# A change to a kernel

A Trainium2 kernel in Tile for eight cores. Each change is traced through the code before it is run; then its result is given, and at the end why.

## The inputs

From the reference program:

~~~python
D_MODEL = 1024
BATCH = 1
SEQ = 128
DEPTH = 2
DEC_BATCH = 1
DEC_SEQ = 512
PAST_LEN = 128
GRID_W = 64
MIX_WIDTH = D_MODEL
A_WIDTH = MIX_WIDTH // 2
A_HEADS = 4
A_DV = A_WIDTH // A_HEADS
A_DK = A_DV
QK = A_HEADS * A_DK
CONV_K = 3
DELTA_CHUNK = 64
B_WIDTH = MIX_WIDTH // 4
B_GROUPS = 4
B_GC = B_WIDTH // B_GROUPS
SGU_CHUNK = 128
C_WIDTH = MIX_WIDTH - A_WIDTH - B_WIDTH
POOL_WINDOWS = (2, 4, 8, 16)
C_GC = C_WIDTH // len(POOL_WINDOWS)
IN_SPLITS = (QK, QK, A_WIDTH, A_WIDTH, 2 * A_HEADS, 2 * A_HEADS, B_WIDTH, B_WIDTH, C_WIDTH)
IN_COLS = sum(IN_SPLITS)
FF_HIDDEN = ((8 * D_MODEL // 3 + 255) // 256) * 256
N_MOD = 6
EPS = 1e-6
kernel_name = 'hybrid_delta_sgu_pool_dit_step'
_first_inputs = setup_float32
_narrow_inputs = setup_float32
~~~

The reference program's inputs, by name, type and shape, before any split over the cores:

~~~text
x_prompt: bfloat16 [1, 128, 1024]
x_sample: bfloat16 [1, 512, 1024]
state_delta: bfloat16 [1, 2, 2, 4, 128, 128]
c: bfloat16 [1, 1024]
c_ctx: bfloat16 [1024]
w_in: bfloat16 [2, 1024, 2832]
conv_w: bfloat16 [2, 3, 1536]
a_log: bfloat16 [2, 2, 4]
dt_bias: bfloat16 [2, 2, 4]
delta_norm_g: bfloat16 [2, 128]
sgu_norm_g: bfloat16 [2, 256]
w_spatial: bfloat16 [2, 4, 128, 128]
b_spatial: bfloat16 [2, 4, 128]
w_pool: bfloat16 [2, 4, 64, 64]
pool_scale: bfloat16 [2, 256]
w_out: bfloat16 [2, 1024, 1024]
norm1_g: bfloat16 [2, 1024]
norm2_g: bfloat16 [2, 1024]
w_mod: bfloat16 [2, 1024, 6144]
b_mod: bfloat16 [2, 6144]
w_gu: bfloat16 [2, 1024, 5632]
w_down: bfloat16 [2, 2816, 1024]
norm_f: bfloat16 [1024]
~~~

## The kernel

This version passes the check below. Parts that the changes do not touch are left out, as marked.

~~~python
import numpy as np
import ml_dtypes
from concourse import mybir, bass
BF = mybir.dt.bfloat16
F32 = mybir.dt.float32
AF = mybir.ActivationFunctionType
ALU = mybir.AluOpType
AX = mybir.AxisListType
# ... lines 9 to 14 stand in the diff
def input_shard_spec():
    a8 = ("core_a", "core_b", "hbm")
    hd = ("core_a", "core_b")
    return {
        "x_prompt": (None, a8, None),
        "x_sample": (None, a8, None),
        "state_delta": (None, None, "hbm", hd, None, None),
        "w_down": (None, a8, None),
        "w_spatial": (None, hd, None, None),
# ... lines 24 to 32 left out
def _consts():
# ... lines 34 to 44 left out
    for g, win in enumerate((2, 4, 8, 16)):
        for which, seg in enumerate((64, 128)):
            for t in range(128):
                s0 = (t // seg) * seg
                p = t - s0
                lo = min(max(p - win // 2, 0), seg)
                hi = min(max(p + win - win // 2, 0), seg)
                pool[g, s0 + lo:s0 + hi, which * 128 + t] += 1.0 / (hi - lo)
# ... lines 53 to 60 left out
def kernel(tc, ins, outs):
    nc = tc.nc
    V, A, G, T, SP = nc.vector, nc.scalar, nc.gpsimd, nc.tensor, nc.sync
# ... lines 64 to 74 left out
    ds = bass.ds
    from contextlib import ExitStack
    with ExitStack() as es:
        P = es.enter_context(tc.sbuf_pool(name="persist", bufs=1))
        W2 = es.enter_context(tc.sbuf_pool(name="work", bufs=2))
        W1 = es.enter_context(tc.sbuf_pool(name="work1", bufs=1))
# ... lines 81 to 83 left out
        def big(nm):
            return PB.tile([128, 1024], F32, name=nm, tag="big")
        def sm(nm):
            return PS.tile([128, 512], F32, name=nm, tag="sm")
        def pt(shape, dt, nm, tag=None):
            return P.tile(shape, dt, name=nm, tag=tag or nm)
        def regs(eng):
            p = eng.partition_id()
            return eng.snap(p), eng.snap(p // 2), eng.snap(p % 2)
        pid, hh, hf = regs(SP)
# ... lines 94 to 99 stand in the diff
        tri = cd[:, 0:128]
        mneg = cd[:, 128:256]
        nm1 = cd[:, 256:384]
        def nml(l):
            return cd[:, 384 + (l - 1) * 64:384 + l * 64]
        poolm = pt([128, 256], BF, "poolm")
        per = pt([128, 4], F32, "per")
        pec = pt([128, 256], F32, "pec")
        dm = pt([128, 2], F32, "dm")
# ... lines 109 to 114 left out
        s0 = pt([128, 2, 128], BF, "s0")
# ... lines 116 to 118 left out
        def act(*a, **kw):
            return chained(lambda: A.activation(*a, **kw))
# ... lines 121 to 128 left out
        def expset():
            chained(lambda: A.preload_act_table_set("natural_log_exp_and_others"))
        def siluset():
            chained(lambda: A.preload_act_table_set("silu_and_others"))
        SP.dma_start(out=stA[0:8, :], in_=ins["c"][0].rearrange("(a b) -> a b", b=128))
        SP.dma_start(out=stA[8:16, :], in_=ins["c_ctx"][:].rearrange("(a b) -> a b", b=128))
        A.dma_start(out=Iw[:], in_=id_d[:, :])
        A.dma_start(out=xl[0:64, :], in_=ins["x_sample"][0])
        A.dma_start(out=xl[64:80, :], in_=ins["x_prompt"][0])
        A.dma_start(out=pec[:], in_=col_d[:, :])
        def load_mod(l, j, gate=None):
# ... lines 140 to 143 left out
            SP.dma_start(out=dst[:], in_=wv[j][:, :, ds(pid * 128, 128)])
            return dst
        bmv = ins["b_mod"][:, :].rearrange("l (j b p) -> (l j) b p", b=8, p=128)
        SP.dma_start(out=stA[16:28, :], in_=bmv[:, ds(pid, 1), :].rearrange("a b p -> a (b p)"))
        G.dma_start(out=stA[28:30, :], in_=ins["norm1_g"][:, :])
        G.dma_start(out=stA[30:32, :], in_=ins["norm2_g"][:, :])
        wm_sc = load_mod(0, 1)
        wm_sh = load_mod(0, 0)
        SP.dma_start(out=per[:], in_=row_d[ds(pid, 1), :, :].rearrange("a p n -> (a p) n"))
        V.memset(stB[:], 1.0)
        cwv = ins["conv_w"][:, :, :].rearrange("l t (c h n) -> (l t) c h n", c=3, h=4)
        for c in range(3):
            SP.dma_start(out=stB[8 + c * 6:14 + c * 6, :], in_=cwv[:, c, ds(hh, 1), :].rearrange("a b n -> a (b n)"))
        SP.dma_start(out=dm[:], in_=dir_d[ds(hf, 1), :, :].rearrange("a p n -> (a p) n"))
        JJ = pt([128, 2, 128], BF, "JJ")
        G.dma_start(out=cd[:], in_=cdir_d[:, :])
        G.dma_start(out=adt[:, 0:2], in_=ins["a_log"][:, :, :].flatten().partition_broadcast(128))
        G.dma_start(out=adt[:, 2:4], in_=ins["dt_bias"][:, :, :].flatten().partition_broadcast(128))
        G.dma_start(out=stB[0:8, :], in_=ins["norm_f"][:].rearrange("(a b) -> a b", b=128))
        G.dma_start(out=stB[26:28, :], in_=ins["delta_norm_g"][:, :])
        G.dma_start(out=stB[28:30, 32:64], in_=ins["pool_scale"][:, :])
        G.dma_start(out=stB[28:30, 96:128], in_=ins["pool_scale"][:, :])
        G.dma_start(out=stB[30:32, :], in_=ins["b_spatial"][:, 0, :])
# ... lines 167 to 169 left out
        V.memset(epc[:], EPS)
        epo = pt([128, 1], F32, "epo")
        V.memset(epo[:], EPS * EPS * 128)
        def wi_load(w, l, which):
# ... lines 174 to 182 left out
            for o, n, c in cols:
                SP.dma_start(out=w[:, :, o:o + n], in_=wv[:, :, c:c + n] if isinstance(c, int) else wv[:, :, ds(c, n)])
# ... lines 185 to 228 left out
        pm = sm("pm0")
# ... lines 230 to 268 left out
        def send(nm, hh_):
            XA = [(pt([128, 4, 512], BF, f"XS{i}{nm}", f"XS{i}"), pt([128, 4, 128], BF, f"XP{i}{nm}", f"XP{i}")) for i in range(2)]
            aps = [[t[:] for t in x] for x in XA]
            with tc.collective(replica_groups=GRP, shared_outs=aps[0] + aps[1], sems=2) as cc:
                incs = []
                for i in range(2):
                    incs.append(sum(cc.remote_dma_broadcast_einops(r8k(XA[i][j]), hh_[i][j][:], remote_sem=cc.sems[i], repeat="R p k f -> S p k R f") for j in range(2)))
# ... lines 276 to 304 left out
        def r8(ap):
            return ap.rearrange("p (r n) -> p r n", r=8)
        def proj(ps, w, c0, c1, XA_, ks=range(8)):
# ... lines 308 to 314 left out
        ep = pt([128, 8, 3, 80], BF, "ep")
        ysd = pt([128, 5, 128], BF, "ysd")
# ... lines 317 to 333 left out
        pv = pt([128, 32], F32, "pv")
# ... lines 335 to 354 left out
        def gate_w(l, w):
            g_ = pt([128, 8, 2], BF, f"gw{l}", "gw")
            v_ = w[:, :, 512:528].rearrange("p k (g i) -> p k g i", i=8)[:, :, :, ds(gi, 1)].rearrange("p k g i -> p k (g i)")
# ... lines 358 to 368 left out
        G.tensor_copy(gate[:], XA[1][1][:, 0, 0:1])
        def after(dst):
            G.tensor_copy(dst, gate[0:dst.shape[0], :])
# ... lines 372 to 376 left out
        G.dma_start(out=sng[:], in_=ins["sgu_norm_g"][:, :].flatten().partition_broadcast(128))
        G.dma_start(out=wsp[:], in_=ins["w_spatial"][:, 0].rearrange("l t s -> t l s"))
        G.dma_start(out=wpl[:], in_=ins["w_pool"][:, 0].rearrange("l c d -> c l d"))
        G.dma_start(out=s0[:], in_=ins["state_delta"][0, :, 0, 0].rearrange("l k e -> k l e"))
        def load_wo(l):
# ... lines 382 to 386 left out
            for d_ in range(2):
                for i_, r0 in enumerate((512, 768)):
                    o_ = d_ * 64 + i_ * 32
                    SP.dma_start(out=b_[o_:o_ + 32], in_=wov[r0:r0 + 256, :].rearrange("(h d p) n -> d p h n", d=2, p=32)[d_])
            SP.dma_start(out=a_[:], in_=wov[0:512, :].rearrange("(r p) n -> p r n", p=128))
            return a_, b_
        def load_ff(l):
            gv = ins["w_gu"][l].rearrange("(k p) n -> p k n", p=128)
            g_ = pt([128, 8, 704], BF, f"wg{l}", "wg")
            d_ = pt([128, 3, 1024], BF, f"wd{l}", "wd")
            after(g_[:, 0, 0:1])
            after(g_[:, 0, 352:353])
            after(d_[:, 0, 0:1])
            after(d_[0:96, 2, 0:1])
            SP.dma_start(out=g_[:, :, 0:352], in_=gv[:, :, ds(pid * 352, 352)])
            SP.dma_start(out=g_[:, :, 352:704], in_=gv[:, :, ds(2816 + pid * 352, 352)])
            SP.dma_start(out=d_[:, 0:2, :], in_=ins["w_down"][l][0:256, :].rearrange("(k p) n -> p k n", p=128))
            SP.dma_start(out=d_[0:96, 2, :], in_=ins["w_down"][l][256:352, :])
            return g_, d_
        def late_consts():
            diags(1)
            sgh = pt([128, 64], F32, "sgh")
            V.tensor_scalar(sgh[:], sng[:], 0.5, None, ALU.mult)
            bsh = pt([128, 2], F32, "bsh")
            V.tensor_scalar(bsh[:], pv[:, 30:32], 0.5, None, ALU.mult)
            pws = sm("pws")
            for l in range(2):
                T.matmul(pws[:, l * 128:(l + 1) * 128], lhsT=wsp[:, l, :], rhs=I, start=True, stop=True)
            wsT = pt([128, 2, 128], BF, "wsT")
            V.tensor_copy(wsT[:], pws[:, 0:256].rearrange("p (l n) -> p l n", l=2))
            wp2 = pt([64, 2, 128], BF, "wp2")
            V.memset(wp2[:], 0.0)
            for d_ in range(2):
                V.tensor_scalar(wp2[:, :, d_ * 64 + 32:d_ * 64 + 64], wpl[:], dm[0:64, d_:d_ + 1], None, ALU.mult)
            return sgh, bsh, wsT, wp2
# ... lines 422 to 427 left out
        GR = ((0, 3), (3, 5))
        a2a = dict(rearrange="R p S f -> S p R f")
        gather = dict(repeat="R p f -> S p R f")
        def mods(l, pm, o):
            modmm(pm, o * 2, slabs[l * 4 + o])
        def mods_out(l, pm):
            n, b0 = (4, 0) if l == 0 else (6, 4)
            m = pt([128, n, 2], F32, f"ml{l}")
            V.tensor_tensor(m[:], pm[:, 0:2 * n].rearrange("p (a s) -> p a s", s=2), mb_[:, b0:b0 + n].unsqueeze(2).to_broadcast([128, n, 2]), ALU.add)
            V.tensor_tensor(m[:], m[:], mg_[:, b0:b0 + n].unsqueeze(2).to_broadcast([128, n, 2]), ALU.mult)
            ML_ = pt([128, 8, 2 * n], F32, f"ML{l}")
            return ML_[:], m[:].rearrange("p a b -> p (a b)"), gather
        def mixer(l, w, gw, XA_):
# ... lines 441 to 446 stand in the diff
            def sel_a(c, ps, parts=(0, 1)):
                if c not in qts:
                    qts[c] = W2.tile([128, 640], BF, name="qt", tag="qt")
                for i in parts:
                    o, n = ((0, 512), (512, 128))[i]
                    A.activation(qts[c][:, o:o + n], ps[:, o:o + n], AF.Identity, scale=dm[:, 0:1])
            def sel_v(c, ps, parts=(0, 1)):
                for i in parts:
                    if i == 0:
                        V.scalar_tensor_tensor(qf[c][:, 1:513], ps[:, 511::-1], dm[:, 1:2], qts[c][:, 0:512], ALU.mult, ALU.add)
                    else:
                        V.scalar_tensor_tensor(qf[c][:, 515:643], ps[:, 639:511:-1], dm[:, 1:2], qts[c][:, 512:640], ALU.mult, ALU.add)
            def conv_feat(c, pc, tps=range(3)):
                for tp_ in tps:
                    D = dg[:, l * 9 + c * 3 + tp_, :]
                    T.matmul(pc[:, 0:512], lhsT=D, rhs=qf[c][:, tp_:tp_ + 512], start=(tp_ == 0), stop=(tp_ == 2))
                    T.matmul(pc[:, 512:640], lhsT=D, rhs=qf[c][:, 514 + tp_:514 + tp_ + 128], start=(tp_ == 0), stop=(tp_ == 2))
            def conv_tok(c, pc, t):
                o = t * 128 if t < 4 else 514
                for tp_ in range(3):
                    T.matmul(pc[:, t * 128:(t + 1) * 128], lhsT=qf[c][:, o + tp_:o + tp_ + 128], rhs=dg[:, l * 9 + c * 3 + tp_, :],
                             start=(tp_ == 0), stop=(tp_ == 2))
            def pj(ps, c, k0, k1):
                proj(ps, w, c * 128, c * 128 + 128, XA_, range(k0, k1))
# ... lines 471 to 476 stand in the diff
            sel_v(1, psk, (0,))
            sel_a(1, psk, (1,))
            pgt = sm("pgt")
            for t in range(5):
                for k in range(8):
                    T.matmul(pgt[:, t * 2:t * 2 + 2], lhsT=lhx(t, k), rhs=gw[:, k, :], start=(k == 0), stop=(k == 7))
            gt = W2.tile([128, 2, 5], F32, name="gt", tag="gt")
            V.tensor_tensor(gt[:], pgt[:, 0:10].rearrange("p (t g) -> p g t", g=2), dtb[:, l, :].unsqueeze(2).to_broadcast([128, 2, 5]), ALU.add)
            ab = W2.tile([128, 2, 5], F32, name="ab", tag="ab")
            V.scalar_tensor_tensor(ab[:], gt[:], -1.0, gt[:], ALU.mult, ALU.max)
            sel_v(1, psk, (1,))
            act(ab[:], ab[:], AF.Exp, scale=-1.0)
            act(ab[:], ab[:], AF.Ln, bias=1.0)
            siluset()
            psq = big("psq")
            pj(psq, 0, 0, 5)
            V.scalar_tensor_tensor(ab[:], gt[:], 0.0, ab[:], ALU.max, ALU.add)
            V.tensor_tensor(ab[:], ab[:], cfc[:, l, :].unsqueeze(2).to_broadcast([128, 2, 5]), ALU.mult)
            hl_ = W2.tile([128, 2, 2, 5], BF, name="hl", tag="hl")
            V.tensor_copy(hl_[:, 0], ab[:])
            V.tensor_tensor(hl_[:, 1], ab[:], hl_[:, 0], ALU.subtract)
            pc = big("pcf")
            conv_feat(1, pc)
            kc = pt([128, 640], BF, "kc")
            act(kc[:], pc[:, 0:640], AF.Silu)
            expset()
            hlv = hl_[:].rearrange("p h c t -> p (h c) t")
            pgf = sm("pgf")
            for t0, t1 in ((0, 4), (4, 5)):
                for r_ in range(2):
                    sl = hlv[:, :, t0:t1]
                    T.matmul(pgf[:, 0:20].rearrange("p (a t) -> p a t", t=5)[:, :, t0:t1], lhsT=JJ[:, r_, :], rhs=sl[:, :, ::-1] if r_ else sl,
                             start=(r_ == 0), stop=(r_ == 1))
            gf4 = pgf[:, 0:20].rearrange("p (h c t) -> p h c t", h=2, c=2)
            ghl = W2.tile([128, 2, 5], BF, name="ghl", tag="ghl")
            V.tensor_copy(ghl[:], gf4[:, :, 1, :])
            lb = W2.tile([128, 2, 5], F32, name="lb", tag="lb")
            V.tensor_copy(lb[:], gf4[:, :, 0, :])
            V.tensor_tensor(lb[:, 0], lb[:, 0], lb[:, 1], ALU.add)
            pj(psq, 0, 5, 8)
            pgc = sm("pgc")
# ... lines 518 to 521 left out
            gcs = W2.tile([128, 2, 5], F32, name="gcs", tag="gcs")
            V.tensor_copy(gcs[:], pgc[:, 0:10].rearrange("p (a t) -> p a t", t=5))
            ex = W2.tile([128, 3, 5], F32, name="ex", tag="ex")
            V.tensor_tensor(ex[:, 1, :], gcs[:, 1], gcs[:, 0], ALU.subtract)
            sqk = W1.tile([128, 640], BF, name="sqk", tag="sqk")
            V.tensor_tensor(sqk[:], kc[:], kc[:], ALU.mult)
            qraw = W1.tile([128, 640], BF, name="qraw", tag="qraw")
            V.tensor_copy(qraw[:], psq[:, 0:640])
            pEs = [sm("pEA"), sm("pEB")]
# ... lines 531 to 534 left out
            def decay_mm(g):
                u0, u1 = GR[g]
                T.matmul(u5(pEs[g][:, 0:(u1 - u0) * 128]), lhsT=I, rhs=mneg.unsqueeze(1).to_broadcast([128, u1 - u0, 128]), start=True, stop=False)
                for u in range(u0, u1):
                    for hl in range(2):
                        T.matmul(cu(pEs, u), lhsT=ghl[:, hl, u:u + 1].to_broadcast([128, 128]), rhs=tri, start=False, stop=(hl == 1 and u == u1 - 1))
            decay_mm(0)
            pn = sm("pn")
# ... lines 543 to 545 left out
            pkT = big("pkT")
            for t in range(5):
                T.matmul(pkT[:, t * 128:(t + 1) * 128], lhsT=kc[:, t * 128:(t + 1) * 128], rhs=I, start=True, stop=True)
            lnn = W2.tile([128, 5], F32, name="lnn", tag="lnn")
            lcj = W2.tile([128, 2, 5], F32, name="lcj", tag="lcj")
            act(lnn[:], pn[:, 0:5], AF.Ln, bias=epc[:, 0:1])
            V.tensor_tensor(lcj[:, 0], lb[:, 0, :], lnn[:], ALU.subtract)
            V.tensor_tensor(lcj[:, 1], lcj[:, 0], gcs[:, 0], ALU.subtract)
            V.tensor_tensor(ex[:, 1, :], ex[:, 1, :], lcj[:, 0], ALU.add)
            dec = pt([128, 5, 128], BF, "dec")
            for t in range(5):
                act(dec[:, t, :], cu(pEs, t), AF.Exp, bias=lcj[:, 1, t:t + 1])
            ktm = pt([128, 5, 128], BF, "ktm")
            V.tensor_copy(ktm[:], u5(pkT[:, 0:640]))
            pkk = [sm("pkA"), sm("pkB")]
# ... lines 561 to 563 left out
            psv = big("psv")
            pj(psv, 2, 0, 3)
            pG = sm("pG")
            for u in range(4):
                for hl in range(2):
                    T.matmul(pG[:, u * 128:(u + 1) * 128], lhsT=ghl[:, hl, u:u + 1].to_broadcast([128, 128]), rhs=tri, start=(hl == 0), stop=(hl == 1))
            act(ex[:, 0, :], gcs[:, 0], AF.Exp)
            act(ex[:, 1, :], ex[:, 1, :], AF.Exp)
            act(ex[:, 2, :], gcs[:, 1], AF.Exp)
            rn0 = W2.tile([128, 5], F32, name="rn0", tag="rn0")
            act(rn0[:], lnn[:], AF.Exp, scale=0.5)
            eg = pt([128, 512], BF, "eg")
            act(eg[:], pG[:], AF.Exp)
            siluset()
            X = pt([128, 5, 128], BF, "X")
            U = pt([128, 5, 128], BF, "U")
            TT = pt([128, 5, 128], BF, "TT")
            for g, (u0, u1) in enumerate(GR):
                V.tensor_tensor(U[:, u0:u1], u5(pkk[g][:, 0:(u1 - u0) * 128]), dec[:, u0:u1], ALU.mult)
            for u0, u1 in GR:
                V.tensor_tensor(X[:, u0:u1], U[:, u0:u1], nm1.unsqueeze(1).to_broadcast([128, u1 - u0, 128]), ALU.mult)
            pj(psv, 2, 3, 6)
            tA = [sm("tA"), sm("tB")]
            for g, (u0, u1) in enumerate(GR):
                for t in range(u0, u1):
                    T.matmul(cu(tA, t), lhsT=X[:, t, :], rhs=I, start=True, stop=False)
                    T.matmul(cu(tA, t), lhsT=I, rhs=I, start=False, stop=True)
            pj(psv, 2, 6, 8)
            for g, (u0, u1) in enumerate(GR):
                V.tensor_copy(TT[:, u0:u1], u5(tA[g][:, 0:(u1 - u0) * 128]))
            for g, (u0, u1) in enumerate(GR):
                V.tensor_tensor(X[:, u0:u1], X[:, u0:u1], I.unsqueeze(1).to_broadcast([128, u1 - u0, 128]), ALU.add)
            Kt = pt([128, 4, 128], BF, "Kt")
            kd = pt([128, 5, 128], BF, "kd")
            G.tensor_tensor(Kt[:], ktm[:, 0:4, :], ex[:, 0, 0:4].unsqueeze(2).to_broadcast([128, 4, 128]), ALU.mult)
            G.tensor_tensor(kd[:], ktm[:], ex[:, 1, :].unsqueeze(2).to_broadcast([128, 5, 128]), ALU.mult)
            for o, n, f0, f1 in ((1, 512, 511, None), (515, 128, 639, 511)):
                q0 = W1.tile([128, n], BF, name=f"q0{n}", tag=f"q0{n}")
                G.tensor_scalar(q0[:], qraw[:, o - 1 if n == 512 else 512:640 if n == 128 else 512], dm[:, 0:1], None, ALU.mult)
                q1 = W1.tile([128, n], BF, name=f"q1{n}", tag=f"q1{n}")
                G.tensor_scalar(q1[:], qraw[:, f0:f1:-1], dm[:, 1:2], None, ALU.mult)
                G.tensor_tensor(qf[0][:, o:o + n], q0[:], q1[:], ALU.add)
            res = {}
            g1 = W1.tile([128, 5, 96], F32, name="g1", tag="g1")
            th = W1.tile([128, 5, 96], F32, name="th", tag="th")
            s2 = W1.tile([128, 5, 64], F32, name="s2", tag="s2")
            gl = pt([128, 5, 96], F32, "gl")
            vn = W1.tile([128, 5, 32], BF, name="vn", tag="vn")
            vtm0 = pt([128, 5, 128], BF, "vtm0")
            vtm = pt([128, 5, 128], BF, "vtm")
            Am = pt([128, 3, 128], BF, "Am")
            def tk(t):
                o = t * 160 if t < 3 else 512 + (t - 3) * 160
                return res["ptk"][:, o:o + 160]
            def tok(t, k0, k1):
                if t == 0 and k0 == 0:
                    res["ptk"] = big("ptk")
                for k in range(k0, k1):
                    T.matmul(tk(t), lhsT=lhx(t, k), rhs=w[:, k, 528:688], start=(k == 0), stop=(k == 7))
            def tok_out(t0, t1):
                o = t0 * 160 if t0 < 3 else 512 + (t0 - 3) * 160
                A.copy(tm[:, t0:t1, :], res["ptk"][:, o:o + (t1 - t0) * 160].rearrange("p (t c) -> p t c", c=160))
            def v_conv(t):
                if t == 0:
                    res["pcv"] = big("pcv")
                conv_tok(2, res["pcv"], t)
            def v_silu():
                act(vtm0[:], u5(res["pcv"][:, 0:640]), AF.Silu)
                G.tensor_tensor(vtm[:], vtm0[:], rn0[:].unsqueeze(2).to_broadcast([128, 5, 128]), ALU.mult)
            def selv(i):
                o, n = ((0, 256), (256, 256), (512, 128))[i]
                if i < 2:
                    V.scalar_tensor_tensor(qf[2][:, 1 + o:1 + o + n], psv[:, 511 - o:(511 - o - n if o == 0 else None):-1], dm[:, 1:2], qts[2][:, o:o + n], ALU.mult, ALU.add)
                else:
                    sel_v(2, psv, (1,))
            def gelu_sq(t0, t1):
                A.activation(g1[:, t0:t1], tm[:, t0:t1, 0:96], AF.Square, scale=0.044715 ** 0.5)
            def gelu_arg(t0, t1):
                V.scalar_tensor_tensor(g1[:, t0:t1], g1[:, t0:t1], 1.0, tm[:, t0:t1, 0:96], ALU.add, ALU.mult)
            def gelu_tanh(t0, t1):
                act(th[:, t0:t1], g1[:, t0:t1], AF.Tanh, scale=0.7978845608028654)
            def gelu_out(t0, t1):
# ... lines 646 to 657 stand in the diff
                res["ppb"] = ppb
            def cross_mm():
                res["pA"] = sm("pA")
                for t in range(3):
                    T.matmul(res["pA"][:, t * 128:(t + 1) * 128], lhsT=kc[:, (t + 1) * 128:(t + 2) * 128], rhs=kc[:, t * 128:(t + 1) * 128], start=True, stop=True)
            def cross_out():
# ... lines 664 to 675 stand in the diff
                    f()
            def hcs(tl, b, sel, u0, u1):
                return tl[:, u0:u1].rearrange("p u (g two b) -> p u g two b", two=2, b=b)[:, :, :, sel, :]
            def hc1(tl, u, b, sel):
                return tl[:, u, :].rearrange("p (g two b) -> p g two b", two=2, b=b)[:, :, sel, :]
            for lv in range(1, 7):
                b = 1 << lv
                ng = 64 // b
                h_ = Hn[lv - 1]
                def pvw(ps, g, o):
                    u0, u1 = GR[g]
                    return ps[:, o:o + (u1 - u0) * 64].rearrange("p (u g b) -> p u g b", u=u1 - u0, b=b)
# ... lines 688 to 691 left out
                for g, (u0, u1) in enumerate(GR):
                    for u in range(u0, u1):
                        T.matmul(pv1(tA[g], g, 0, u), lhsT=U[:, u, :], rhs=hc1(TT, u, b, 0), start=True, stop=True)
                    V.tensor_tensor(hcs(h_, b, 0, u0, u1), pvw(tA[g], g, 0),
                                    nml(lv).rearrange("p (g b) -> p g b", b=b).unsqueeze(1).to_broadcast([128, u1 - u0, ng, b]), ALU.mult)
                    if lv < 6:
                        pT2.append(sm("pT2"))
                        T.matmul(pvw(pT2[g], g, 0), lhsT=I, rhs=hcs(TT, b, 0, u0, u1), start=True, stop=True)
                run(f1, lv)
                run(d1, lv)
                for g, (u0, u1) in enumerate(GR):
                    if lv < 6:
                        for u in range(u0, u1):
                            T.matmul(pv1(pT2[g], g, 0, u), lhsT=X[:, u, :], rhs=hc1(h_, u, b, 0), start=False, stop=True, skip_group_check=True)
                        A.copy(hcs(TT, b, 0, u0, u1), pvw(pT2[g], g, 0))
                    for u in range(u0, u1):
                        T.matmul(pv1(tA[g], g, 192, u), lhsT=h_[:, u, :], rhs=hc1(X, u, b, 1), start=True, stop=True)
                    V.tensor_tensor(hcs(X, b, 1, u0, u1), hcs(X, b, 1, u0, u1), pvw(tA[g], g, 192), ALU.add)
                run(e, lv)
                run(d2, lv)
                run(f2, lv)
                if lv == 5:
                    cross_mm()
# ... lines 715 to 807 stand in the diff
                T.matmul(oreg[i], lhsT=Ss[i], rhs=qd[:, i * 128:(i + 1) * 128], start=True, stop=False)
                T.matmul(oreg[i], lhsT=vts[i][:], rhs=qkd[:, i, :], start=False, stop=True)
            op = pt([128, 8, 80], BF, "op")
            opv = op[:, :, 0:64].rearrange("p (u r) n -> p u r n", r=2)
            otp = W1.tile([128, 128], BF, name="otp", tag="otp")
            otA = W1.tile([128, 256], BF, name="otA", tag="otA")
            otB = W1.tile([128, 256], BF, name="otB", tag="otB")
            def flip(ps, nat, u_lo, u_hi):
                rev = ps[:, 255::-1]
                for j, u in enumerate((u_lo, u_hi)):
                    V.scalar_tensor_tensor(opv[:, u], rev[:, j * 128:(j + 1) * 128].rearrange("p (r n) -> p r n", r=2), dm[:, 1:2],
# ... lines 819 to 851 stand in the diff
            for t in range(5):
                acc(pY[:, t * 128:(t + 1) * 128], ysd[:, t, :], I)
# ... lines 854 to 859 stand in the diff
            if l == 0:
                items.append(mitem)
            else:
                sta = pt([128, 8, 256], BF, "sta", "dp0")
                items.append((sta[:], stp[:].rearrange("p l e -> p (l e)"), gather))
            xchgs_each(items)
            pwm = sm("pwm")
            for _ in range(NMID):
                T.matmul(pwm[:], lhsT=I, rhs=zer[:], start=True, stop=True)
            if l == 0:
                MLs[0] = mitem[0]
            gcol = full(MLs[0][:, :, 0:2] if l == 0 else MLs[1][:, :, 4:6], "gf", W2)
            if l == 1:
                for l_ in range(2):
                    for d_ in range(2):
                        SP.dma_start(out=outs[2][0, l_, d_].rearrange("h k e -> k h e"),
                                     in_=sta[:].rearrange("p (h d) f -> p h d f", d=2)[:, :, d_, l_ * 128:(l_ + 1) * 128])
            eav = EA[:].rearrange("p (h d) n -> p h d n", d=2)
            oav = OA[:].rearrange("p (h d) n -> p h d n", d=2)
            po = sm("po")
# ... lines 880 to 897 stand in the diff
                    T.matmul(blk(pmx, f), lhsT=wo[1][:, h_, f * 128:(f + 1) * 128], rhs=eb[:, h_, :], start=(f % 4 == 0 and h_ == 0), stop=True, skip_group_check=True)
            for f in range(8):
                for h_ in range(4):
                    acc(blk(pmx, f), wo[0][:, h_, f * 128:(f + 1) * 128], yh[:, h_, :])
            add_x(gcol, [half(pmx, 0), half(pmx, 1)])
        def ffn(XA_, wgd_, gc):
            g_, d_ = wgd_
            acts = []
            for j, (c0, n) in enumerate(((0, 128), (128, 128), (256, 96))):
                pg = big("pg")
                pu = big("pu")
                if j == 0:
                    for ks in (range(4), range(4, 8)):
                        proj(pg, g_, c0, c0 + n, XA_, ks)
                        proj(pu, g_, 352 + c0, 352 + c0 + n, XA_, ks)
                else:
                    proj(pg, g_, c0, c0 + n, XA_)
                    proj(pu, g_, 352 + c0, 352 + c0 + n, XA_)
                sg = W2.tile([128, 640], BF, name="sg", tag="sg")
                act(sg[0:n, :], pg[0:n, 0:640], AF.Silu)
# ... lines 918 to 920 left out
            expset()
            drs = []
            for h_ in range(2):
                dp = pt([128, 8, 320], BF, f"dp{h_}")
                for q_ in range(4):
                    f = h_ * 4 + q_
                    pdn = big("pdn")
                    for k, (ac, n) in enumerate(acts):
                        T.matmul(pdn[:, 0:512], lhsT=d_[0:n, k, f * 128:(f + 1) * 128], rhs=ac[0:n, 0:512], start=(k == 0), stop=(k == 2))
                        T.matmul(pdn[:, 512:640], lhsT=d_[0:n, k, f * 128:(f + 1) * 128], rhs=ac[0:n, 512:640], start=(k == 0), stop=(k == 2))
                    o0 = q_ * 80
                    if q_ % 2 == 0:
                        A.activation(dp[:, :, o0:o0 + 64], r8(pdn[:, 0:512]), AF.Identity, scale=gc[:, f, 0:1])
                        V.tensor_scalar(dp[:, :, o0 + 64:o0 + 80], r8(pdn[:, 512:640]), gc[:, f, 1:2], None, ALU.mult)
                    else:
                        V.tensor_scalar(dp[:, :, o0:o0 + 64], r8(pdn[:, 0:512]), gc[:, f, 0:1], None, ALU.mult)
                        A.activation(dp[:, :, o0 + 64:o0 + 80], r8(pdn[:, 512:640]), AF.Identity, scale=gc[:, f, 1:2])
                dr = pt([128, 8, 320], BF, f"dr{h_}", f"XS{h_}")
                xchg(dr[:], dp[:], rearrange="R p S f -> S p R f")
# ... lines 940 to 944 left out
            for h_ in range(2):
                s_ = slice(h_ * 4, h_ * 4 + 4)
                V.tensor_tensor(xf[:, s_, :], xf[:, s_, :], half(psu, h_), ALU.add)
        MLs = [None, None]
        late = None
        for l in range(2):
            if l == 0:
                late = late_consts()
# ... lines 953 to 957 left out
            if l == 0:
                G.tensor_copy(gate[:], XA[1][1][:, 0, 0:1])
# ... lines 960 to 966 left out
            if l == 0:
                pm = sm("pm2")
                for o_ in range(6):
                    mods(1, pm, o_)
                mitem = mods_out(1, pm)
                xchgs_each([mitem])
                MLs[1] = mitem[0]
            ffn(XA, wgd, M[:, :, o + 4:o + 6])
            if l == 0:
# ... lines 976 to 978 left out
                G.tensor_copy(gate[:], XA[1][1][:, 0, 0:1])
                wgd = load_ff(1)
        xa = W1.tile([128, 8, 80], BF, name="xb", tag="xb")
        for h_ in range(2):
            k_ = slice(h_ * 4, h_ * 4 + 4)
            V.tensor_tensor(xa[:, k_], xf[:, k_], pv[:, h_ * 4:h_ * 4 + 4].unsqueeze(2).to_broadcast([128, 4, 80]), ALU.mult)
# ... lines 985 to 1009 left out
~~~

## The check

Each version is built for the chip and then run in the instruction-level simulator with its race detector on. The run must end, and the outputs must be finite and agree with the reference within bounds. A version can fail by a data race, a semaphore race, a deadlock, NaN or inf, wrong values, a read of memory that it has not written, or a refusal by the build. The simulator fills memory that was never written with NaN and refuses most reads of bytes that still belong to an earlier tile. Tile gives a tile its slot at its first write; tiles of one tag take their slots in the order in which the code first writes them, while other ready work may be reordered; a deadlock over slots is found when the kernel is built. The race detector takes semaphore waits and drains, with what follows from them, as order. Queue order serves between TensorE's matmuls and transposes, except in the row-tile case below; on another engine it does not order a compute instruction's write after an earlier compute instruction's read, whatever the distance. It also counts as data races, when nothing orders them, two engines on one PSUM bank and 32-partition quadrant, reads included; two matmuls from different row tiles of one tiling mode into one bank and quadrant; and two Pool instructions in which different Q7 cores both read or both write the same 16 partitions, the cores being counted from each operand's start partition. A wait on an engine's compute instruction covers its earlier compute instructions. Most reads of SBUF or PSUM bytes last written under another tensor's name are refused, padding included.

## Change 1, to the kernel above

~~~diff
--- before.py
+++ after.py
@@ -9,6 +9,7 @@
 GRP = [list(range(8))]
 EPS = 1e-6
 NEG = -30000.0
+QE = 0.128
 NSLAB = 10
 NMID = 6
 NWARM = 8
@@ -94,6 +95,8 @@
         oth = SP.snap(hh * 2 + (1 - hf))
         vp = V.partition_id()
         gi = V.snap((vp % 2) * 4 + vp // 2)
+        vhf = V.snap(vp % 2)
+        vq = V.snap(vp // 4)
         Iw = pt([128, 128], BF, "Iw")
         I = Iw[:]
         cd = pt([128, 768], BF, "cd")
@@ -441,6 +444,7 @@
             with tc.manual_schedule(engines={mybir.EngineType.PE, mybir.EngineType.Activation, mybir.EngineType.DVE}):
                 return mixer_body(l, w, gw, XA_)
         def mixer_body(l, w, gw, XA_):
+            sgh, bsh, wsT, wp2 = late
             def u5(ap):
                 return ap.rearrange("p (u n) -> p u n", n=128)
             qts = {}
@@ -471,6 +475,10 @@
             def lhx(t, k):
                 return xs(XA_, k)[:, t * 128:(t + 1) * 128] if t < 4 else xp(XA_, k)
             tm = pt([128, 5, 160], F32, "tm")
+            xz = pt([128, 8, 320], BF, "xz", "dp0")
+            for i in range(2):
+                V.tensor_copy(xz[:, i * 4:i * 4 + 4, 0:256], XA_[i][0][:, :, ds(vhf * 256, 256)])
+                V.tensor_copy(xz[:, i * 4:i * 4 + 4, 256:320], XA_[i][1][:, :, ds(vhf * 64, 64)])
             psk = big("psk")
             pj(psk, 1, 0, 8)
             sel_a(1, psk, (0,))
@@ -646,12 +654,28 @@
                 V.scalar_tensor_tensor(gl[:, t0:t1], th[:, t0:t1], 1.0, tm[:, t0:t1, 0:96], ALU.add, ALU.mult)
             def gelu_s2(t0, t1):
                 A.activation(s2[:, t0:t1], gl[:, t0:t1, 0:64], AF.Square)
+            gls = W1.tile([128, 5, 32], F32, name="gls", tag="gls")
+            glm = W1.tile([128, 5, 2, 32], F32, name="glm", tag="glm")
+            def sgu_pre(t0, t1):
+                n = t1 - t0
+                G.tensor_tensor(gls[:, t0:t1], gl[:, t0:t1, 0:32], sgh[:, l * 32:(l + 1) * 32].unsqueeze(1).to_broadcast([128, n, 32]), ALU.mult)
+                for d_ in range(2):
+                    G.tensor_scalar(glm[:, t0:t1, d_], gl[:, t0:t1, 64:96], dm[:, d_:d_ + 1], None, ALU.mult)
             def sgu_norm():
                 rv = W2.tile([128, 5], F32, name="rv", tag="rv")
                 V.tensor_reduce(rv[:], s2[:], axis=AX.X, op=ALU.add)
                 V.tensor_scalar(rv[:], rv[:], 1.0 / 64, 4 * EPS, ALU.mult, ALU.add)
                 G.tensor_tensor(rv[:], rv[:], mhalf[:], ALU.pow)
-                G.tensor_tensor(vn[:], gl[:, :, 0:32], rv[:].unsqueeze(2).to_broadcast([128, 5, 32]), ALU.mult)
+                G.tensor_tensor(vn[:], gls[:], rv[:].unsqueeze(2).to_broadcast([128, 5, 32]), ALU.mult)
+            def z_mm(k0, k1):
+                if k0 == 0:
+                    res["psz"] = big("psz")
+                for k in range(k0, k1):
+                    T.matmul(res["psz"][:, 0:320], lhsT=w[:, k, 384:512], rhs=xz[:, k, :], start=(k == 0), stop=(k == 7))
+            def z_out():
+                for lo, n, o in ((0, 64, 0), (64, 16, 256)):
+                    act(ep[:, :, 0, lo:lo + n].rearrange("p (a r) n -> p a r n", a=2),
+                        res["psz"][:, o:o + 4 * n].rearrange("p (r n) -> p r n", r=4).unsqueeze(1).to_broadcast([128, 2, 4, n]), AF.Silu)
             def pool_in():
                 ppb = W1.tile([128, 5, 64], BF, name="ppb", tag="ppb")
                 G.tensor_copy(ppb[:], tm[:, :, 96:160])
@@ -664,12 +688,12 @@
                 for t in range(3):
                     A.activation(Am[:, t, :], res["pA"][:, t * 128:(t + 1) * 128], AF.Identity, scale=ex[:, 0, t + 1:t + 2])
             L = lambda f, *a: (lambda: f(*a))
-            f1 = {1: [L(tok, 0, 0, 4)], 2: [L(tok, 1, 0, 4)], 3: [L(tok, 2, 0, 4)], 4: [L(tok, 3, 0, 4)], 5: [L(v_conv, 2), L(v_conv, 3)], 6: [L(tok, 4, 0, 4)]}
-            f2 = {1: [L(tok, 0, 4, 8)], 2: [L(tok, 1, 4, 8)], 3: [L(tok, 2, 4, 8), L(tok_out, 0, 3)], 4: [L(tok, 3, 4, 8), L(v_conv, 0), L(v_conv, 1)],
-                  5: [L(v_conv, 4), v_silu], 6: [L(tok, 4, 4, 8), L(tok_out, 3, 5), pool_in]}
-            e = {1: [], 2: [], 3: [], 4: [L(gelu_sq, 0, 3)], 5: [L(gelu_tanh, 0, 3)], 6: [L(gelu_s2, 0, 3)]}
-            d1 = {1: [], 2: [L(selv, 1)], 3: [], 4: [], 5: [], 6: []}
-            d2 = {1: [L(selv, 0)], 2: [L(selv, 2)], 3: [], 4: [L(gelu_arg, 0, 3)], 5: [L(gelu_out, 0, 3)], 6: []}
+            f1 = {1: [L(tok, 0, 0, 4)], 2: [L(tok, 1, 0, 4)], 3: [L(tok, 2, 0, 4)], 4: [L(tok, 3, 2, 8)], 5: [L(v_conv, 0), L(v_conv, 1), L(v_conv, 2)], 6: [L(z_mm, 0, 3)]}
+            f2 = {1: [L(tok, 0, 4, 8)], 2: [L(tok, 1, 4, 8)], 3: [L(tok, 2, 4, 8), L(tok_out, 0, 3), L(tok, 3, 0, 2)], 4: [L(tok, 4, 0, 8), L(tok_out, 3, 5), pool_in],
+                  5: [L(v_conv, 3), L(v_conv, 4), v_silu], 6: []}
+            e = {1: [], 2: [], 3: [], 4: [L(gelu_sq, 0, 3)], 5: [L(gelu_tanh, 0, 3), L(gelu_sq, 3, 5)], 6: [L(gelu_tanh, 3, 5), L(gelu_s2, 0, 3)]}
+            d1 = {1: [], 2: [L(selv, 1)], 3: [], 4: [], 5: [], 6: [L(gelu_arg, 3, 5)]}
+            d2 = {1: [L(selv, 0)], 2: [L(selv, 2)], 3: [], 4: [L(gelu_arg, 0, 3)], 5: [L(gelu_out, 0, 3), L(sgu_pre, 0, 3)], 6: []}
             sel_a(2, psv)
             def run(d, lv):
                 for f in d[lv]:
@@ -715,93 +739,94 @@
                     cross_out()
             def acc(o, lhsT, rhs):
                 return T.matmul(o, lhsT=lhsT, rhs=rhs, start=False, stop=True, skip_group_check=True)
-            sgh, bsh, wsT, wp2 = late
+            nx1 = W2.tile([128, 5], F32, name="nx1", tag="nx1")
+            G.tensor_scalar(nx1[:], ex[:, 1, :], -1.0, None, ALU.mult)
+            S = s0[:, l, :]
+            pw = sm("pw")
+            for t in range(4):
+                T.matmul(pw[:, t * 128:(t + 1) * 128], lhsT=Kt[:, t, :], rhs=X[:, t, :], start=True, stop=True)
+            wTa = pt([128, 4, 128], BF, "wTa")
+            V.tensor_scalar(wTa[:, 0, :], pw[:, 0:128], -1.0, None, ALU.mult)
+            def wta(t):
+                V.tensor_scalar(wTa[:, t, :], pw[:, t * 128:(t + 1) * 128], ex[:, 2, t - 1:t], -1.0, ALU.mult, ALU.mult)
+            wta(1)
+            pzt = sm("pzt")
+            def pz(i):
+                return pzt[:, i * 128:(i + 1) * 128]
+            T.matmul(pz(0), lhsT=X[:, 0, :], rhs=vtm[:, 0, :], start=True, stop=True, skip_group_check=True)
+            for i in range(1, 4):
+                acc(pz(i), X[:, i, :], vtm[:, i, :])
             pK = sm("pK")
             for t in range(3):
                 T.matmul(pK[:, t * 128:(t + 1) * 128], lhsT=Am[:, t, :], rhs=X[:, t + 1, :], start=True, stop=True)
-            pw = sm("pw")
-            for t in range(4):
-                T.matmul(pw[:, t * 128:(t + 1) * 128], lhsT=Kt[:, t, :], rhs=X[:, t, :], start=True, stop=True)
-            nx1 = W2.tile([128, 5], F32, name="nx1", tag="nx1")
-            G.tensor_scalar(nx1[:], ex[:, 1, :], -1.0, None, ALU.mult)
-            wTa = pt([128, 4, 128], BF, "wTa")
-            V.tensor_scalar(wTa[:, 0, :], pw[:, 0:128], -1.0, None, ALU.mult)
-            for t in range(1, 4):
-                V.tensor_scalar(wTa[:, t, :], pw[:, t * 128:(t + 1) * 128], ex[:, 2, t - 1:t], -1.0, ALU.mult, ALU.mult)
+            acc(pz(0), wTa[:, 0, :], S)
             Gm = pt([128, 3, 128], BF, "Gm")
             for t in range(3):
                 A.activation(Gm[:, t, :], pK[:, t * 128:(t + 1) * 128], AF.Identity, scale=nx1[:, t:t + 1])
-            pzt = sm("pzt")
-            def pz(i):
-                return pzt[:, i * 128:(i + 1) * 128]
-            S = s0[:, l, :]
-            T.matmul(pz(0), lhsT=X[:, 0, :], rhs=vtm[:, 0, :], start=True, stop=True, skip_group_check=True)
-            for i in range(1, 4):
-                acc(pz(i), X[:, i, :], vtm[:, i, :])
-            gelu_sq(3, 5)
-            gelu_arg(3, 5)
-            gelu_tanh(3, 5)
-            pcq = big("pcq")
-            conv_feat(0, pcq, (0,))
-            acc(pz(0), wTa[:, 0, :], S)
-            acc(pz(1), wTa[:, 1, :], S)
-            conv_feat(0, pcq, (1, 2))
-            qc = pt([128, 640], BF, "qc")
-            act(qc[:], pcq[:, 0:640], AF.Silu)
-            A.activation(ep[:, :, 2, 0:64], r8(qc[:, 0:512]), AF.Square, scale=(EPS * 128 * 128) ** 0.5)
-            A.activation(ep[:, :, 2, 64:80], r8(qc[:, 512:640]), AF.Square, scale=(EPS * 128 * 128) ** 0.5)
-            psz = big("psz")
-            qkd = pt([128, 5, 128], BF, "qkd")
-            qd = pt([128, 512], BF, "qd")
-            vtp = W2.tile([128, 128], BF, name="vtp", tag="vtp")
-            sg1 = W1.tile([128, 5, 32], F32, name="sg1", tag="sg1")
-            ys = W1.tile([128, 5, 32], BF, name="ys", tag="ys")
             Ss = [S]
             vts = []
-            def step(i):
+            def vstep(i):
                 vt = pt([128, 128], BF, f"vt{i}")
                 V.tensor_copy(vt[:], pz(i))
                 vts.append(vt)
-                if i < 3:
-                    acc(pz(i + 1), Gm[:, i, :], vt[:])
-                    pS = sm("pS")
-                    T.matmul(pS[:, 0:128], lhsT=kd[:, i, :], rhs=vt[:], start=True, stop=True)
-                    return pS
+            def gstep(i):
+                acc(pz(i + 1), Gm[:, i, :], vts[i][:])
+                pS = sm("pS")
+                T.matmul(pS[:, 0:128], lhsT=kd[:, i, :], rhs=vts[i][:], start=True, stop=True)
+                return pS
             def state(i, pS):
                 Sn = pt([128, 128], BF, f"S{i}")
                 V.scalar_tensor_tensor(Sn[:], Ss[i], ex[:, 2, i:i + 1], pS[:, 0:128], ALU.mult, ALU.add)
                 Ss.append(Sn[:])
-                if i < 2:
-                    acc(pz(i + 2), wTa[:, i + 2, :], Sn[:])
-            pS = step(0)
+            vstep(0)
+            acc(pz(1), wTa[:, 1, :], S)
+            pcq = big("pcq")
+            conv_feat(0, pcq, (0,))
+            pS = gstep(0)
+            wta(2)
+            wta(3)
+            gelu_out(3, 5)
+            gelu_s2(3, 5)
+            conv_feat(0, pcq, (1,))
+            vstep(1)
+            state(0, pS)
+            sgu_norm()
+            sgu_pre(3, 5)
             pp = sm("pp")
             T.matmul(pp[:, 0:128], lhsT=X[:, 4, :], rhs=vtm[:, 4, :], start=True, stop=True)
-            pj(psz, 3, 0, 2)
-            state(0, pS)
-            gelu_out(3, 5)
-            gelu_s2(3, 5)
-            pS = step(1)
-            V.tensor_copy(vtp[:], pp[:, 0:128])
-            sgu_norm()
+            pS = gstep(1)
+            acc(pz(2), wTa[:, 2, :], Ss[1])
+            conv_feat(0, pcq, (2,))
+            qc = pt([128, 640], BF, "qc")
+            act(qc[:], pcq[:, 0:640], AF.Silu)
+            vtp = W2.tile([128, 128], BF, name="vtp", tag="vtp")
+            A.copy(vtp[:], pp[:, 0:128])
+            vstep(2)
+            state(1, pS)
+            z_mm(3, 6)
+            pS = gstep(2)
+            acc(pz(3), wTa[:, 3, :], Ss[2])
+            z_mm(6, 8)
+            z_out()
+            G.tensor_tensor(ep[:, :, 2, 0:64], r8(qc[:, 0:512]), r8(qc[:, 0:512]), ALU.mult)
+            G.tensor_tensor(ep[:, :, 2, 64:80], r8(qc[:, 512:640]), r8(qc[:, 512:640]), ALU.mult)
+            vstep(3)
+            state(2, pS)
+            qd = pt([128, 512], BF, "qd")
+            V.tensor_tensor(qd[:], qc[:, 0:512], eg[:], ALU.mult)
             pkq = big("pkq")
+            qkd = pt([128, 5, 128], BF, "qkd")
             for t in range(5):
                 T.matmul(pkq[:, t * 128:(t + 1) * 128], lhsT=kc[:, t * 128:(t + 1) * 128], rhs=qc[:, t * 128:(t + 1) * 128], start=True, stop=True)
-            pj(psz, 3, 2, 4)
-            state(1, pS)
-            pS = step(2)
-            V.tensor_tensor(qkd[:], u5(pkq[:, 0:640]), dec[:], ALU.mult)
-            G.tensor_tensor(qd[:], qc[:, 0:512], eg[:], ALU.mult)
-            pj(psz, 3, 4, 8)
-            state(2, pS)
-            step(3)
-            zs = W1.tile([128, 640], BF, name="zs", tag="zs")
-            act(zs[:], psz[:, 0:640], AF.Silu)
-            G.tensor_scalar(ep[:, :, 0, 0:64], r8(zs[:, 0:512]), pv[:, 26 + l:27 + l], None, ALU.mult)
-            G.tensor_scalar(ep[:, :, 0, 64:80], r8(zs[:, 512:640]), pv[:, 26 + l:27 + l], None, ALU.mult)
+            for u0, u1 in ((0, 3), (3, 5)):
+                V.tensor_tensor(qkd[:, u0:u1], u5(pkq[:, u0 * 128:u1 * 128]), dec[:, u0:u1], ALU.mult)
             ppl = big("ppl")
             for t in range(5):
                 T.matmul(ppl[0:64, t * 128:(t + 1) * 128], lhsT=res["ppb"][:, t, :], rhs=poolm[:, (0 if t < 4 else 128):(128 if t < 4 else 256)], start=True, stop=True)
             pd = W1.tile([64, 640], BF, name="pd", tag="pd")
+            A.copy(pd[:], ppl[0:64, 0:640])
+            psg = sm("psg")
+            T.matmul(psg[:, 0:160].rearrange("p (t c) -> p t c", t=5), lhsT=wsT[:, l, :], rhs=vn[:], start=True, stop=True)
             poA = sm("poA")
             oreg = {1: poA[:, 0:128], 2: poA[:, 128:256]}
             def o_mm(i):
@@ -819,33 +844,22 @@
                                            nat[:, j * 128:(j + 1) * 128].rearrange("p (r n) -> p r n", r=2), ALU.mult, ALU.add)
             o_mm(1)
             o_mm(2)
-            A.activation(otA[:], poA[:, 0:256], AF.Identity, scale=dm[:, 0:1])
             poB = sm("poB")
             oreg.update({0: poB[:, 0:128], 3: poB[:, 128:256]})
             o_mm(0)
             o_mm(3)
-            A.activation(otB[:], poB[:, 0:256], AF.Identity, scale=dm[:, 0:1])
-            A.copy(pd[:], ppl[0:64, 0:640])
-            flip(poA, otA, 1, 2)
-            flip(poB, otB, 0, 3)
             pSp = sm("pSp")
             T.matmul(pSp[:, 0:128], lhsT=vtp[:], rhs=qkd[:, 4, :], start=True, stop=True)
             T.matmul(pSp[:, 128:256], lhsT=kd[:, 4, :], rhs=vtp[:], start=True, stop=True)
+            A.activation(otA[:], poA[:, 0:256], AF.Identity, scale=dm[:, 0:1])
+            A.activation(otB[:], poB[:, 0:256], AF.Identity, scale=dm[:, 0:1])
             A.activation(otp[:], pSp[:, 0:128], AF.Identity, scale=dm[:, 0:1])
+            for d_ in range(2):
+                V.scalar_tensor_tensor(ysd[:, :, d_ * 64:d_ * 64 + 32], psg[:, 0:160].rearrange("p (t c) -> p t c", t=5), bsh[:, l:l + 1], glm[:, :, d_], ALU.add, ALU.mult)
+            flip(poA, otA, 1, 2)
+            flip(poB, otB, 0, 3)
             V.scalar_tensor_tensor(op[:, :, 64:80], pSp[:, 127::-1].rearrange("p (r n) -> p r n", n=16), dm[:, 1:2],
                                    otp[:].rearrange("p (r n) -> p r n", n=16), ALU.mult, ALU.add)
-            psg = sm("psg")
-            T.matmul(psg[:, 0:160].rearrange("p (t c) -> p t c", t=5), lhsT=wsT[:, l, :], rhs=vn[:], start=True, stop=True)
-            V.tensor_tensor(sg1[:], psg[:, 0:160].rearrange("p (t c) -> p t c", t=5), sgh[:, l * 32:(l + 1) * 32].unsqueeze(1).to_broadcast([128, 5, 32]), ALU.mult)
-            V.scalar_tensor_tensor(ys[:], sg1[:], bsh[:, l:l + 1], gl[:, :, 64:96], ALU.add, ALU.mult)
-            for d_ in range(2):
-                V.tensor_scalar(ysd[:, :, d_ * 64:d_ * 64 + 32], ys[:], dm[:, d_:d_ + 1], None, ALU.mult)
-            expset()
-            if l == 0:
-                pm = sm("pm1")
-                for o in range(4):
-                    mods(0, pm, o)
-                mitem = mods_out(0, pm)
             pY = big("pY")
             T.matmul(pY[:, 0:512], lhsT=wp2[:, l, :], rhs=pd[:, 0:512], start=True, stop=True, skip_group_check=True)
             T.matmul(pY[:, 512:640], lhsT=wp2[:, l, :], rhs=pd[:, 512:640], start=True, stop=True, skip_group_check=True)
@@ -854,6 +868,12 @@
             A.activation(ep[:, :, 1, 0:64], r8(pY[:, 0:512]), AF.Identity, scale=pv[:, 28 + l:29 + l])
             A.activation(ep[:, :, 1, 64:80], r8(pY[:, 512:640]), AF.Identity, scale=pv[:, 28 + l:29 + l])
             A.copy(stp[:, l, :], pSp[:, 128:256])
+            expset()
+            if l == 0:
+                pm = sm("pm1")
+                for o in range(4):
+                    mods(0, pm, o)
+                mitem = mods_out(0, pm)
             EA = pt([128, 8, 240], BF, "EA")
             OA = pt([128, 8, 80], BF, "OA")
             items = [(OA[:], op[:], a2a), (EA[:], ep[:].rearrange("p s a n -> p s (a n)"), a2a)]
@@ -880,18 +900,18 @@
             os_ = W1.tile([128, 4, 80], BF, name="os", tag="os")
             V.tensor_tensor(os_[:], oav[:, :, 0, :], oav[:, :, 1, :], ALU.add)
             so = W1.tile([128, 4, 80], BF, name="so", tag="so")
-            A.activation(so[:], os_[:], AF.Square)
+            A.activation(so[:], os_[:], AF.Square, scale=1.0 / QE)
             T.matmul(po[:, 0:320], lhsT=ones[:], rhs=so[:].rearrange("p h n -> p (h n)"), start=True, stop=False, skip_group_check=True)
             T.matmul(po[:, 0:320].rearrange("p (h n) -> p h n", h=4), lhsT=ones[:], rhs=eav[:, :, 0, 160:240], start=False, stop=True, skip_group_check=True)
             eb = W1.tile([128, 4, 80], BF, name="eb", tag="eb")
             V.tensor_tensor(eb[:], eav[:, :, 0, 80:160], eav[:, :, 1, 80:160], ALU.add)
             ro = W1.tile([128, 4, 80], F32, name="ro", tag="ro")
-            act(ro[:], po[:, 0:320].rearrange("p (h n) -> p h n", h=4), AF.Ln, bias=epo[:, 0:1], scale=1.0 / 128)
+            act(ro[:], po[:, 0:320].rearrange("p (h n) -> p h n", h=4), AF.Ln, bias=epo[:, 0:1], scale=QE * QE / 128)
             act(ro[:], ro[:], AF.Exp, scale=-0.5)
             og = W1.tile([128, 4, 80], F32, name="og", tag="og")
-            V.tensor_tensor(og[:], os_[:], eav[:, :, 0, 0:80], ALU.mult)
+            V.tensor_tensor(og[:].unsqueeze(2), os_[:].unsqueeze(2), eav[:, :, ds(vq, 1), 0:80], ALU.mult)
             yh = W1.tile([128, 4, 80], BF, name="yh", tag="yh")
-            V.tensor_tensor(yh[:], og[:], ro[:], ALU.mult)
+            V.scalar_tensor_tensor(yh[:], og[:], pv[:, 26 + l:27 + l], ro[:], ALU.mult, ALU.mult)
             pmx = pair("pmx")
             for f in range(8):
                 for h_ in range(4):
~~~

### Trace

1. The diff, hunk by hunk.
   - Constants: `QE = 0.128`.
   - Registers: `vhf = vp % 2` and `vq = vp // 4` on the Vector engine.
   - `mixer_body`: the unpack of `late` moves to the top.
   - New `xz`, [128,8,320] bf16, pool tag "dp0", four Vector copies from XA.
   - New `gls` [128,5,32] and `glm` [128,5,2,32] fp32 in W1. `sgu_pre`, `z_mm` and `z_out` are new, and `vn` is now made from `gls`.
   - Level schedule: tok 3 and 4, v_conv, the gelu pieces, `z_mm(0,3)` and `sgu_pre(0,3)` move.
   - Tail: pw, pzt, pK, the recurrence, qc, z, qkd, psg, poA/poB and pSp are reordered. `zs`, `sg1` and `ys` are gone.
   - `expset` and `pm1` come after the `stp` copy.
   - Post-exchange: the QE scale, z taken at `ds(vq, 1)`, and the norm gain moved into `yh`.

2. QE. The old term was q² times EPS·128·128 = 0.016384. Now the sum holds os²/QE² + q², and Ln scales it by QE²/128. QE² = 0.128² = 0.016384, so the argument is os²/128 + 0.016384·q²/128, as before. The value agrees.

3. Token halves of z. With vhf = 0, xz takes sample columns 0:256 and prompt columns 0:64; with vhf = 1, 256:512 and 64:128. All lie inside [128,4,512] and [128,4,128]. `z_out` writes slot s = a·4 + r from r·64, the same for both a. Destination 0 reads d = vq = 0, r = 0, tokens 0:64. Destination 5 reads d = 1, r = 1, tokens 256+64 = 320 = 5·64. Destination 7 reads 256+192 = 448 = 7·64. For the prompt, 64 + 3·16 = 112 = 7·16. Indices agree. Weight columns 384:512 are those of the old `pj(psz, 3, ...)`. Whether both cores of a head hold the same z columns depends on left-out lines of `wi_load`; nothing is concluded from that.

4. Tag "dp0". Does xz clash with `dp0` of ffn or with `sta`? First writes run xz (l=0), dp0 (ffn), xz (l=1), sta, dp0. The last reader of xz is `z_mm(6, 8)`, traced before `ep` is sent and before `sta` is named. The size is 8·320·2 = 5120 bytes, equal to dp0's. Each first write needs only earlier-traced readers to end, so no cycle appears here.

5. Matmul of z. `z_mm(0,3)`, `(3,6)`, `(6,8)` cover k = 0 to 7, start at k = 0 and stop at k = 7, with 320 fp32 columns = 1280 bytes in one bank. `z_out` reads psz[:, 256:256+64], ending at 320. All columns read were written. Between the pieces, other groups go to other tiles, and two live tiles do not share a bank, so their start flags leave these bits alone.

6. Recurrence on pzt. `T.matmul(pz(0), ... start=True)` clears the bank's bits; the first `acc` on pz(1..3) then overwrites, as the Trainium skill's page on PSUM gives for a clear bit. pz(0) gets wTa[0]·S before `vstep(0)`. pz(1) gets wTa[1]·S and `gstep(0)` before `vstep(1)`. pz(2) gets `gstep(1)` and Ss[1], which `state(0, pS)` appended, before `vstep(2)`. pz(3) gets `gstep(2)` and Ss[2] from `state(1, pS)` before `vstep(3)`. wta(2) and wta(3) precede their uses. Complete.

7. PSUM slots. In the tail, pw, pzt, pK and pS are the first four "sm" tiles; pp comes after Gm has read pK and wta(3) has read pw. psg, poA, poB and pSp are all four live at once, after pzt's last read at `vstep(3)` and pS's at `state(2, pS)`. The bufs of PS and PB are in left-out lines. With four sm banks and two big pairs (4 + 2·2 = 8 banks) the order has no cycle: psz and pcq are the two live big tiles, and pkq follows `z_out` and the silu of pcq.

8. The level schedule for gelu. Tokens 0..2: `tok_out(0,3)` at level 3, square and arg at level 4, tanh and out at level 5, then `sgu_pre(0, 3)`, then `gelu_s2(0,3)` at level 6. Tokens 3..4: tok 3 has k 0..1 at level 3 and 2..7 at level 4, tok 4 all of k at level 4, then `tok_out(3,5)`; square at level 5, arg at d1 of level 6, tanh at e of level 6. `gelu_out(3, 5)` and `gelu_s2(3, 5)` come in the tail. ptk's tok 3 sits in the second bank (512 on), and its start at k = 0 precedes all its own k; tok 4's start comes after tok 3 has stopped. Each read has its earlier write so far.

9. `gls`: who writes each row before `vn` reads it? The writer is `G.tensor_tensor(gls[:, t0:t1], gl[:, t0:t1, 0:32], ...)`, called for rows 0:3 at level 5 and for rows 3:5 in the tail. The reader is `G.tensor_tensor(vn[:], gls[:], rv[:]...)` inside `sgu_norm`, and it takes all five rows.
   - Order in the tail: `state(0, pS)`, then `sgu_norm()`, then `sgu_pre(3, 5)`.
   - So at l = 0 the read of gls[:, 3:5], bytes 384 to 639 of each partition's 640, is traced before any write to it.

10. Could the scheduler turn these two round? Both are Pool instructions, and Pool is outside the `manual_schedule` set, so Pool work may be reordered. The traced order is read of `gls[:]`, then write of `gls[:, 3:5]`, and Tile records that as a write after a read. The write is kept behind the read; no reordering can supply the data. Does another line write those rows? `gls` appears only in its declaration, in `sgu_pre` and in `vn`. There is no memset. At l = 0 the tag "gls" has had no earlier tile, so the rows are unwritten. At l = 1 the slot would still hold the l = 0 tile's rows.

11. Consequence. The read at l = 0 takes bytes that the kernel has not written under this tile. Without a refusal, the fill is NaN, and vn rows t = 3, 4 would carry it into `psg`, then `ysd`, pY and `ep`. The first event is the read itself.

12. The remaining places. `glm` rows 3:5 are written by `sgu_pre(3, 5)` well before `ysd` reads them on the Vector engine, so that tile is sound. `ysd` has one PSUM input (psg) with the fp32 SBUF `glm`; applying `sgh` before the token contraction commutes, as it is per channel. `G.tensor_tensor(ep[:, :, 2, ...])` has only SBUF operands. The gain `pv[:, 26 + l:27 + l]` in `yh` is per partition, matching its old use on z. W1 changes by +640 + 1280 − 640 − 320 − 1280 bytes, a shrink.

13. Weighing. The QE algebra, the halves of z, the recurrence and the slots hold on the printed lines. The one definite fault is the call order `sgu_norm()` before `sgu_pre(3, 5)`, met in the first layer on every schedule and on every core. It should show as a read of memory never written; the nearest alternative label is NaN from the fill.

Verdict before the run: it reads memory that it has not written, or goes out of bounds (chance of passing: 4 in 100).

### Result

The version read memory that it had not written, or went out of bounds.

~~~text
concourse.bass_interp.WorkerFailure: Worker process crashed during simulation: 1 (exit code 1), 2 (exit code 1), 3 (exit code 1), 4 (exit code 1), 5 (exit code 1), 6 (exit code 1), 7 (exit code 1), 8 (exit code 1)
Worker 1 raised RuntimeError: Attempt to read data for sbuf tensor gls_687 (id: 122) accessed memory that's partially uninitialized
(The other workers' errors are in this exception's `raised`, and on stderr.)
~~~

## Trying a fix

Step 9 of the trace found this fault: the message's `gls_687` is the tile `gls`, which `vn` reads whole inside `sgu_norm()` before `sgu_pre(3, 5)` has written rows 3:5. The repair has to put that call first.

~~~diff
--- before.py
+++ after.py
@@ -791,6 +791,6 @@
             vstep(1)
             state(0, pS)
+            sgu_pre(3, 5)
             sgu_norm()
-            sgu_pre(3, 5)
             pp = sm("pp")
             T.matmul(pp[:, 0:128], lhsT=X[:, 4, :], rhs=vtm[:, 4, :], start=True, stop=True)
~~~

After the swap, rows 0:3 and 3:5 of `gls` are both written before `vn` reads them, and `gelu_out(3, 5)` already precedes the new place of `sgu_pre(3, 5)`. No tile, matmul or semaphore count is added, so space and the PSUM order stay as they were. The remaining risk is a fault after the recurrence that the crash hid, such as the z halves or the slice by `vq`; both agree on the printed lines. Chance of passing: 86 in 100.

The patched version passed the check.

The run confirms that the swap ends the refused read and that the whole change then agrees with the reference in the simulator; the patched version was not run on a chip. The patch cures the fault: the rows are now filled before they are read. It adds no wait beyond that need and gives up no part of the change. Any place after `gelu_out(3, 5)` and before `sgu_norm()` would serve as well.

## Why change 1 failed

The deciding rule rests on the code and on how Tile tracks it: a read traced before a write becomes a write after a read, so the order that is kept holds the data back instead of supplying it. Before the change `vn` read `gl` directly, and both calls of `gelu_out` stood ahead of `sgu_norm()`.

A chip would be harmed too, by the code (not run): rows 3:5 of `vn` would be made from whatever bytes lay there, and `psg`, `ysd` and `pY` carry them on into `ep`.

The trace in hindsight. The trace reached the real cause; step 9 decided it, and step 10 showed that reordering could not rescue it. Both hold.

Step 7 rested on left-out lines, the bufs of PS and PB, and assumed four sm banks and two big pairs. Step 3 left the z columns of the two cores of a head to unprinted lines of `wi_load`. The pass of the patched version, which keeps both, shows for the simulator that neither the slot order nor the z columns make this version fail; it does not show what the left-out lines say.

To carry over. When a whole-tile operand is replaced by a new tile filled in pieces by a helper, list every call of that helper and check that all pieces are written, in code order, before the whole-tile read.
